# A change to a kernel

A Trainium2 kernel in raw Bass. Each change is traced through the code before it is run; then its result is given, and at the end why.

## The inputs

From the reference program:

~~~python
D_MODEL = 1024
BATCH = 1
SEQ = 128
DEPTH = 2
DEC_BATCH = 1
DEC_SEQ = 512
PAST_LEN = 128
GRID_W = 64
N_HEADS = 8
HEAD_K = 128
HEAD_V = 128
HK = N_HEADS * HEAD_K
HV = N_HEADS * HEAD_V
QKV_W = 2 * HK + HV
N_PROJ = QKV_W + HV + 4 * N_HEADS
CONV_K = 5
CHUNK = 64
POOL_WINDOWS = (2, 4, 8, 16)
N_POOL_GROUPS = 4
GC = D_MODEL // N_POOL_GROUPS
D_FF = 2816
N_EXPERTS = 8
TOP_K = 2
D_FF_E = 1408
N_DN = (DEPTH + 1) // 2
N_POOL = DEPTH // 2
N_DENSE = (DEPTH + 1) // 2
N_MOE = DEPTH // 2
ALPHA = (2.0 * DEPTH) ** 0.25
BETA_INIT = (8.0 * DEPTH) ** -0.25
EPS = 1e-6
kernel_name = 'hybrid_deltanet_pool_dit_step'
_drawn_inputs = setup_inputs
def setup_inputs(seed: int = 0) -> dict:
    key = jax.random.key(seed)
    ks = jax.random.split(key, 32)
    f32 = jnp.float32
    def nrm(k, shape, s):
        return jax.random.normal(k, shape, f32) * s
    dt = jnp.exp(jax.random.uniform(ks[12], (N_DN, 2, N_HEADS), f32, math.log(1e-3), math.log(1e-1)))
    return {
        'x_prompt': nrm(ks[0], (BATCH, SEQ, D_MODEL), 1.0),
        'x_sample': nrm(ks[1], (DEC_BATCH, DEC_SEQ, D_MODEL), 1.0),
        'state_dn': nrm(ks[2], (DEC_BATCH, N_DN, 2, N_HEADS, HEAD_K, HEAD_V), 0.1),
        'c': nrm(ks[3], (DEC_BATCH, D_MODEL), 1.0),
        'c_ctx': nrm(ks[4], (D_MODEL,), 1.0),
        'ada_w': nrm(ks[5], (DEPTH, D_MODEL, 6 * D_MODEL), 0.5 * D_MODEL ** -0.5),
        'ada_b': nrm(ks[6], (DEPTH, 6 * D_MODEL), 0.02),
        'ln_g': 1.0 + nrm(ks[7], (DEPTH, 2, D_MODEL), 0.02),
        'ln_b': nrm(ks[8], (DEPTH, 2, D_MODEL), 0.02),
        'dn_w_in': nrm(ks[9], (N_DN, D_MODEL, N_PROJ), D_MODEL ** -0.5),
        'dn_conv': nrm(ks[10], (N_DN, CONV_K, QKV_W), CONV_K ** -0.5),
        'dn_a_log': jnp.log(jax.random.uniform(ks[11], (N_DN, 2, N_HEADS), f32, 1.0, 16.0)),
        'dn_dt_bias': dt + jnp.log(-jnp.expm1(-dt)),
        'dn_norm_g': 1.0 + nrm(ks[13], (N_DN, HEAD_V), 0.02),
        'dn_w_out': nrm(ks[14], (N_DN, HV, D_MODEL), HV ** -0.5 * BETA_INIT),
        'pool_w': nrm(ks[15], (N_POOL, N_POOL_GROUPS, GC, GC), GC ** -0.5 * BETA_INIT),
        'pool_b': nrm(ks[16], (N_POOL, D_MODEL), 0.02),
        'pool_scale': 1.0 + nrm(ks[17], (N_POOL, D_MODEL), 0.02),
        'ffn_w_gu': nrm(ks[18], (N_DENSE, D_MODEL, 2 * D_FF), D_MODEL ** -0.5),
        'ffn_w_down': nrm(ks[19], (N_DENSE, D_FF, D_MODEL), D_FF ** -0.5 * BETA_INIT),
        'moe_router': nrm(ks[20], (N_MOE, D_MODEL, N_EXPERTS), D_MODEL ** -0.5),
        'moe_w_gu': nrm(ks[21], (N_MOE, N_EXPERTS, D_MODEL, 2 * D_FF_E), D_MODEL ** -0.5),
        'moe_w_down': nrm(ks[22], (N_MOE, N_EXPERTS, D_FF_E, D_MODEL), D_FF_E ** -0.5 * BETA_INIT),
    }
def setup_inputs(seed=0):
    import zlib
    import numpy as np
    out = dict(_drawn_inputs(seed))
    spreads = {}
    factors = {'state_dn': 8.0, 'dn_norm_g': 8.0, 'pool_b': 8.0, 'pool_scale': 8.0}
    for name, (base, spread) in spreads.items():
        noise = np.random.default_rng([zlib.crc32(name.encode()), seed]).standard_normal(out[name].shape)
        drawn = base * np.exp(spread * noise) if base else spread * noise
        out[name] = __import__('jax').numpy.asarray(drawn.astype(out[name].dtype))
    for name, factor in factors.items():
        out[name] = (out[name] * factor).astype(out[name].dtype)
    return out
~~~

## The kernel

This version passes the check below. Parts that the changes do not touch are left out, as marked.

~~~python
from contextlib import ExitStack
import numpy as np
import concourse.bass as bass
from concourse import mybir
F32 = mybir.dt.float32
F32R = mybir.dt.float32r
I32 = mybir.dt.int32
U32 = mybir.dt.uint32
ALU = mybir.AluOpType
ACT = mybir.ActivationFunctionType
AX = mybir.AxisListType
P = 128
D = 1024
KD = D // P
T = 5
NT = T * P
H = 8
FE = 1408
KF = FE // P
GRID_W = 64
WINDOWS = (2, 4, 8, 16)
ALPHA = (2.0 * 2) ** 0.25
EPS = 1e-6
RING = 3
LEVELS = 7
SLOTS = 18
HALVES = 4
IDENT, LT, ONES = range(3)
POOL = 3
N_CONST = POOL + 2 * len(WINDOWS)
LE, GE, GT = range(N_CONST, N_CONST + 3)
LEVEL = GT + 1
N_ALL = LEVEL + 2 * LEVELS
def shape_constants():
    r = np.arange(P)[:, None]
    c = np.arange(P)[None, :]
    m = np.zeros((P, N_ALL, P), np.float32)
    m[:, IDENT] = r == c
    m[:, LE] = r <= c
    m[:, GE] = r >= c
    m[:, LT] = r < c
    m[:, GT] = r > c
    m[:, ONES] = 1.0
    for lv in range(LEVELS):
        s = 1 << lv
        off = (r // (2 * s) == c // (2 * s)) & (r % (2 * s) >= s) & (c % (2 * s) < s)
        m[:, LEVEL + lv] = off
        m[:, LEVEL + LEVELS + lv] = off.T
    for kind, seg in enumerate((P, GRID_W)):
        for g, w in enumerate(WINDOWS):
            for t in range(P):
                base = t // seg * seg
                lo, hi = max(t - w // 2, base), min(t - w // 2 + w, base + seg)
                m[lo:hi, POOL + kind * len(WINDOWS) + g, t] = 1.0 / (hi - lo)
                m[t, POOL + kind * len(WINDOWS) + g, t] -= 1.0
    return m
class Ring:
    def __init__(self):
        self.base = 0
    def slot(self, k):
        return (self.base + k) % RING
    def loaded(self, k, i=0, per=0):
        return 32 * ((self.base + k) // RING + 1) + i * (32 * (per // RING))
    def freed(self, k, i=0, per=0):
        return 2 * (self.base + k + 1) + i * (2 * per)
def split_count(k, s, e=0):
    return 2 * k + s + 1 + 2 * RING + e * 36
def half_rows(k, s):
    return 1 if k in (14, 17) and s == 1 else 2
def backbone(nc, A, out_prompt, out_sample, out_state, mod_dram, h_dram, xs_dram, ys_dram, xpark):
    with ExitStack() as ctx:
        def sb(name, shape, dt=F32):
            return ctx.enter_context(nc.sbuf_tensor(name, shape, dt))
        def sem(name):
            return ctx.enter_context(nc.semaphore(name))
# ... lines 76 to 102 left out
        def stage():
            return ctx_all.enter_context(ExitStack())
# ... lines 105 to 109 left out
        zeros = sb("zeros", [P, D])
# ... lines 111 to 113 left out
        scratch = sb("scratch", [P, 11556])
# ... lines 115 to 137 left out
        xs_stage = x
        def carve(buf, off, n, **dims):
            ap = buf[:, off:off + n]
            if not dims:
                return ap
            names = " ".join(dims)
            return ap.rearrange(f"p ({names}) -> p {names}", **dims)
        early = xT[0:2, :, :].rearrange("p k t -> p (k t)")
        brow = early[:, 0:1536].rearrange("p (b n) -> p b n", b=3)
        mrow = early[:, 1536:3072].rearrange("p (b n) -> p b n", b=3)
        oT = carve(big, 0, H * NT, h=H, t=NT)
        vn_t = carve(big, H * NT, 3 * NT, c=3, t=NT)
        cbuf = carve(scratch, 0, 3 * 648, c=3, t=648)
        offd = carve(scratch, 0, 2 * NT, d=2, t=NT)
        cv = carve(scratch, 1944, 3 * 644, c=3, t=644)
        vt = carve(scratch, 1944, 2 * NT, d=2, t=NT)
        sq = carve(scratch, 3876, 2 * NT, d=2, t=NT)
        inv = sq
        invT = carve(scratch, 5156, 2 * NT, d=2, t=NT)
        qkT = carve(scratch, 6436, 2 * NT, d=2, t=NT)
# ... lines 158 to 161 left out
        R = gm
        rowsf = dnrows[:, :]
        ex = rowsf[:, 0:4 * NT].rearrange("p (j t) -> p j t", j=4)
        def per_tile(ap):
            return ap.rearrange("p (t c) -> p t c", t=T)
        qTk = rowsf[:, 4 * NT:6 * NT].rearrange("p (j t) -> p j t", j=2)
        modc = [modcol[:, 0, :], modcol[:, 1, :]]
        def u_all(d):
            return vt[:, d, :]
        def wT(d):
            return inv[:, d, :]
        def kdec(d):
            return ex[:, 2 * d, :]
        PP = [ctx.enter_context(nc.psum_tensor(f"pp{i}", [P, 1024], F32)) for i in range(4)]
        def bank(i):
            return PP[i // 2][:, 512 * (i % 2):512 * (i % 2) + 512]
        names = """consts_in x_in small_in cond_ps cond_ready mod_ps mod_row conv_ps conv_cols
            slot_free modcol_ps modcol_ready scp1_ready xt_ps xt_ready z_ps z_ready ab_ps gate_step
            gate_act cum_ps q_k_v_ps conv_in conv_step silu_done tok_ps sq_done v_ready ss_done rn_step
            qkn head_ps qkT_ready gram_ps gram_sb gm_ready decay_ps ex_ready a_step w_step inv_init
            off_ready vt_ps vt_sb upd_x_ps upd_y_ps inv_upd r_ready kdec_ready u_ps wt_ps u_sb wt_sb
            s_read_ps s_add_ps vn_ready o_upd s_upd sp_ready state_in state_out sqo_done sso_done
            rno_step og_step ogT_ps oT_ready res_ps res_step ln_step ln_rstd rows_in poolrows_in mrows_in
            hp_step poolT_ps poolT_sb pool_ps pool_step logit_ps route_step route_act final_out cbuf_zero
            pool_const gate_arg xs_zero slot_hi rowcount mrow1 hrow_ready h_out xs_scattered x_parked x_back hcol_ps hcol_ready rank_ps tbl_ready y_in comb_step""".split()
        S = {n: sem(n) for n in names}
        slot_loaded = [sem(f"slot_loaded{i}") for i in range(RING)]
# ... lines 189 to 191 left out
        F = [{n: sem(f"{n}{l}") for n in ("gu_ps", "sil_done", "h_done", "hT_ps", "hTh_ready", "hTl_ready",
# ... lines 193 to 195 left out
        yg_in = [sem(f"yg_in{t}") for t in range(T)]
        def cmat(m, n=0):
            buf, m = (cm, m) if m < N_CONST else (cmd, m - N_CONST)
            return buf[:, m:m + 1, :] if n else buf[:, m, :]
# ... lines 200 to 202 left out
        UNSPLIT = (ring_of[0].base, ring_of[0].base + 1)
        def hi_count(l, m, e=0):
            return (76 if l else 0) + m + 1 + e * 36
        ident = cm[:, IDENT, :]
        block = ctx.enter_context(nc.Block())
        c5 = lambda ap: ap.rearrange("p (a b) -> p a b", b=1) if False else ap
        def col_bc(ap):
            return ap.to_broadcast([P, T, P])
        def mat_bc(m):
            return cmat(m, 1).to_broadcast([P, T, P])
        AB0, SPA, SPB, G_, BETA, EG, EK, EL, BG, TMP, NA, T2 = range(12)
        def gcol(which, d, hd):
            return gates5[:, which, :, bass.ds(hd + 8 * d, 1)]
        LN_STEPS = 8
        ROUTE_SEL = 23
        @block.sync
        def _(sp):
# ... lines 220 to 224 left out
            sp.dma_start(convr[:, :], A["dn_conv"][0].rearrange("j (c p) -> (j c) p", p=P)).then_inc(S["small_in"], 16)
            def fill(k, parts, i=0, per=0, l=None):
                if l is None:
                    sp.wait_ge(S["slot_free"], ring.freed(k, i, per))
                else:
                    sp.wait_ge(slot_split[l], 2 * (k + 1) + i * (2 * per))
                for dst, src in parts(ring.slot(k)):
                    sp.dma_start(dst, src).then_inc(slot_loaded[ring.slot(k)], 16)
            def cols512(w, k0, nk, c0):
                wv = w.rearrange("(k p) n -> p k n", p=P)
                a = (nk + 1) // 2
                def parts(s):
                    return [(wring[:, s, 0:a, :], wv[:, k0:k0 + a, bass.ds(c0, 512)]),
                            (wring[:, s, a:nk, :], wv[:, k0 + a:k0 + nk, bass.ds(c0, 512)])]
                return parts
# ... lines 240 to 258 left out
                    def parts(s, c=c):
                        dst = wring[:, s, 0:2, :].rearrange("p a (b n) -> p (a b) n", n=P)
                        return [(dst[:, 4 * a:4 * a + 4, :], w_in[:, 4 * a:4 * a + 4, bass.ds(hd * P + D * c, P)])
                                for a in range(2)]
# ... lines 263 to 272 left out
                        def parts(s, j=j, w=w, a=a):
                            return [(wring[:, s, 0:4, w * u:w * u + w],
                                     gv[:, 4 * a:4 * a + 4, bass.ds(up_off[u] + 256 * j, w)]) for u in range(2)]
# ... lines 276 to 282 left out
            def read_ahead(l, w):
                for k in range(2):
                    sp.wait_ge(slot_split[l], 2 * (k + 1) + 36 * (8 if l else 2))
                    for dst, src in cols512(w, 4 * k, 4, 0)(ring.slot(k)):
                        sp.dma_start(dst, src).then_inc(slot_loaded[ring.slot(k)], 16)
                ring.base += 2
            def park(l):
                sp.wait_ge(S["slot_free"], 2 * UNSPLIT[l] + 2 * RING)
                sp.wait_ge(S["hrow_ready"], 2 * T * (1 + 2 * l))
                if l == 0:
                    sp.dma_start(h_dram.rearrange("(t p) d -> p t d", p=P), hrow[:, :, :]).then_inc(S["h_out"], 16)
                sp.dma_start(xpark.rearrange("(t p) d -> p t d", p=P), x[:, :, :]).then_inc(S["x_parked"], 16)
            def unpark(l):
                f = F[l]
                if l == 0:
                    last = 30
                else:
                    last = sp.value_load(tbl[0:1, 1, 9:10], min_val=9, max_val=SLOTS) * 2
                sp.wait_ge(f["xsT_ps"], last)
                sp.wait_ge(S["x_parked"], 16 * (l + 1))
                sp.dma_start(x[:, :, :], xpark.rearrange("(t p) d -> p t d", p=P)).then_inc(S["x_back"], 16)
# ... lines 304 to 310 left out
            def parts(s):
                dst = wring[:, s, :, :].rearrange("p a (b n) -> p (a b) n", n=256)
                return [(dst[:, 4 * a:4 * a + 4, :], wp[:, 4 * a:4 * a + 4, :]) for a in range(2)]
# ... lines 314 to 329 left out
        def _(pe):
            ring = Ring()
            pe.sem_inc(S["slot_free"], 2 * RING)
            def slot(k, i=0, per=0):
                pe.wait_ge(slot_loaded[ring.slot(k)], ring.loaded(k, i, per))
                return ring.slot(k)
            def gemm5(k, nk, lhs, c0, first, last, done, i=0, per=0, n=512, free=None):
                s = slot(k, i, per)
                for t in range(T):
                    if first and free is not None:
                        free(t)
                    for kk_ in range(nk):
                        mm = pe.matmul(bank(t)[:, 0:n], lhs(c0 + kk_, t), wring[:, s, kk_, 0:n],
                                       start=(first and kk_ == 0), stop=(last and kk_ == nk - 1))
                    if last:
                        mm.then_inc(done, 1)
                if not last:
                    mm.then_inc(S["slot_free"], 2)
# ... lines 348 to 373 left out
            def transpose_x():
                pe.wait_ge(S["x_in"], 32)
                for t in range(T):
                    if t >= 4:
                        pe.wait_ge(S["xt_ready"], 2 * (t - 3))
                    for k in range(KD):
                        mm = pe.transpose(PP[t % 4][:, k * P:(k + 1) * P], x[:, t, k * P:(k + 1) * P], ident)
                    mm.then_inc(S["xt_ps"], 1)
            pe.wait_ge(S["modcol_ready"], 2)
            transpose_x()
            def lhs_x(k, t):
                return xT[:, k, t * P:(t + 1) * P]
            def lhs_o(k, t):
                return oT[:, k, t * P:(t + 1) * P]
# ... lines 388 to 408 left out
            def tiles(j):
                return slice(j * P, (j + 1) * P)
            def mm5(dst, lhs, rhs, sig, n):
                for t in range(T):
                    mm = pe.matmul(dst[:, tiles(t)], lhs(t), rhs(t), start=True, stop=True)
                mm.then_inc(S[sig], 1)
            with pe.Fori(0, H) as hd:
# ... lines 416 to 426 left out
                for c in range(3):
                    pe.wait_ge(S["silu_done"], hd * 3 + (c + 1))
                    for t in range(T):
                        o = 0 if t == 0 else 132 + (t - 1) * P
                        mm = pe.transpose(PP[c][:, tiles(t)], cv[:, c, o:o + P], ident)
                    mm.then_inc(S["tok_ps"], 1)
                for c in range(2):
                    pe.wait_ge(S["qkn"], hd * 2 + (c + 1))
# ... lines 435 to 445 left out
                    if j >= 2:
                        pe.wait_ge(S["gram_sb"], hd * 2 + (j - 1))
                    pe.matmul(PP[j][:, 0:512], cmat(m), gm[:, j, 0:512], start=True, stop=True)
                    pe.matmul(PP[j][:, 512:NT], cmat(m), gm[:, j, 512:NT], start=True, stop=True)\
                        .then_inc(S["decay_ps"], 1)
                def vt_level(n):
                    d = n % 2
                    pe.wait_ge(S["off_ready"], hd * 14 + (n + 1))
                    if n < 2:
                        pe.wait_ge(S["inv_init"], hd * 4 + 4)
                        pe.wait_ge(S["ex_ready"], hd * 4 + 4)
                    else:
                        pe.wait_ge(S["inv_upd"], hd * 28 + 2 * (n - 1))
                    mm5(PP[d], lambda t: offd[:, d, tiles(t)], lambda t: invT[:, d, tiles(t)], "vt_ps", 1)
                def xy_level(n):
                    d = n % 2
                    pe.wait_ge(S["vt_sb"], hd * 14 + (n + 1))
                    mm5(PP[d], lambda t: inv[:, d, tiles(t)], lambda t: vt[:, d, tiles(t)], "upd_x_ps", 1)
                    mm5(PP[2 + d], lambda t: vt[:, d, tiles(t)], lambda t: inv[:, d, tiles(t)], "upd_y_ps", 1)
                for lv in range(LEVELS):
                    for d in range(2):
                        vt_level(2 * lv + d)
                    for d in range(2):
                        xy_level(2 * lv + d)
                for d in range(2):
                    pe.wait_ge(S["inv_upd"], hd * 28 + (26 + 2 * d))
                    pe.wait_ge(S["r_ready"], hd * 4 + 4)
                    mm5(PP[d], lambda t: invT[:, d, tiles(t)], lambda t: R[:, d, tiles(t)], "u_ps", 1)
                    mm5(PP[2 + d], lambda t: R[:, 2 + d, tiles(t)], lambda t: invT[:, d, tiles(t)], "wt_ps", 1)
                pe.wait_ge(S["u_sb"], hd * 2 + 2)
                pe.wait_ge(S["wt_sb"], hd * 2 + 2)
                pe.wait_ge(S["kdec_ready"], hd * 2 + 2)
                for k in range(T):
                    for d in range(2):
# ... lines 480 to 513 left out
                def xs_group(i, t, g, b):
                    pe.wait_ge(f["xTl_ready"], 2 * (i + t) + (g + 1))
                    for k in range(4):
                        mm = pe.transpose(bank(b)[:, k * P:(k + 1) * P],
                                          xs_stage[:, t, (4 * g + k) * P:(4 * g + k + 1) * P], ident)
                    mm.then_inc(f["xsT_ps"], 1)
                def h_group(q, j, t):
                    pe.wait_ge(f["h_done"], q + 1)
                    pe.wait_ge(f["hTl_ready"], q + 1)
                    for c in range(2 if j < 5 else 1):
                        mm = pe.transpose(bank(7)[:, c * P:(c + 1) * P], hbuf[:, t, c * P:(c + 1) * P], ident)
                    mm.then_inc(f["hT_ps"], 1)
                def nest(n, body, t=0):
                    body(t)
                    if t + 1 < T:
                        if isinstance(n, int):
                            nest(n, body, t + 1)
                        else:
                            with pe.If(n > t + 1):
                                nest(n, body, t + 1)
# ... lines 534 to 656 left out
        def _(pool):
# ... lines 658 to 661 left out
            def load_rows(n, layer, which, ln):
                for r in range(2):
                    pool.dma_start(rows[:, r, :], mod_dram[layer, r, which * D:(which + 1) * D].partition_broadcast(P))\
                        .then_inc(S["rows_in"], 16)
                pool.dma_start(rows[:, 2, :], A["ln_g"][layer, ln].partition_broadcast(P)).then_inc(S["rows_in"], 16)
                pool.dma_start(rows[:, 3, :], A["ln_b"][layer, ln].partition_broadcast(P)).then_inc(S["rows_in"], 16)
            def load_mod_rows(layer, sub):
                for r in range(2):
                    for i in range(2):
                        w = 3 * sub + 1 - i
                        pool.dma_start(mrows[:, 2 * i + r, :], mod_dram[layer, r, w * D:(w + 1) * D].partition_broadcast(P))\
                            .then_inc(S["mrows_in"], 16)
            def low_halves(l):
                ring_p = ring_of[l]
                def low(k, s, e=0, per=0):
                    nk = half_rows(k, s)
                    w = 256 if k in (10, 11) else 512
                    hs = (2 * k + s) % HALVES
                    pool.wait_ge(S["slot_hi"], hi_count(l, 2 * k + s, e))
                    pool.tensor_tensor(wlo[:, hs, 0:nk, 0:w], wring[:, ring_p.slot(k), 2 * s:2 * s + nk, 0:w],
                                       whi[:, hs, 0:nk, 0:w].bitcast(F32), ALU.subtract).then_inc(slot_split[l], 1)
# ... lines 683 to 691 left out
            def rstds(n):
                for t in range(T):
                    m = n * T + t
                    pool.wait_ge(S["ln_step"], (m * LN_STEPS) + 3)
                    pool.tensor_scalar(rstd[:, 0, t:t + 1], lnmv[:, t, 1:2], EPS, None, ALU.add).then_inc(S["ln_rstd"], 1)
                    pool.wait_ge(S["ln_rstd"], 2 * m + 1)
                    pool.tensor_tensor(rstd[:, 1, t:t + 1], rstd[:, 0, t:t + 1], mhalf[:, 0:1], ALU.pow).then_inc(S["ln_rstd"], 1)
# ... lines 699 to 706 left out
            zrow = zeros[:, :].rearrange("p (o d) -> p o d", o=1)
            pool.dma_start(xs_dram.rearrange("(t p) d -> p t d", p=P), zrow.to_broadcast([P, SLOTS, D])).then_inc(S["xs_zero"], 16)
            pool.dma_start(ys_dram.rearrange("(t p) d -> p t d", p=P)[:, 2 * T:, :], zrow.to_broadcast([P, SLOTS - 2 * T, D]))\
                .then_inc(S["xs_zero"], 16)
            with pool.Fori(0, H) as hd:
                pool.wait_ge(S["oT_ready"], hd + 1)
# ... lines 713 to 717 left out
                    pool.wait_ge(S["ss_done"], hd * 4 + 2 * (c + 1))
                    pool.tensor_tensor(ss[:, 4 + c, :], ss[:, 2 + c, :], mhalf[:, :], ALU.pow).then_inc(S["rn_step"], 1)
                for d in range(2):
                    for dst in (inv, invT):
                        pool.tensor_tensor(per_tile(dst[:, d, :]), mat_bc(IDENT), mat_bc(ONES), ALU.mult)\
                            .then_inc(S["inv_init"], 1)
                for n in range(2 * LEVELS):
                    lv, d = n // 2, n % 2
                    pool.wait_ge(S["a_step"], hd * 4 + (2 * d + 2))
                    if n < 2:
                        pool.wait_ge(S["conv_step"], hd * 15 + 15)
                    else:
                        pool.wait_ge(S["vt_ps"], hd * 14 + (n - 1))
                    pool.tensor_tensor(per_tile(offd[:, d, :]), per_tile(ex[:, 2 * d, :]),
                                       mat_bc(LEVEL + LEVELS * d + lv), ALU.mult).then_inc(S["off_ready"], 1)
                pool.wait_ge(S["decay_ps"], hd * 4 + 4)
                pool.wait_ge(S["v_ready"], hd + 1)
                for d in range(2):
                    pool.tensor_tensor(per_tile(R[:, d, :]), per_tile(vn_t[:, 2, :]), col_bc(gcol(BETA, d, hd)), ALU.mult)\
                        .then_inc(S["r_ready"], 1)
                for d in range(2):
                    pool.tensor_tensor(per_tile(R[:, 2 + d, :]), per_tile(vn_t[:, 1, :]), col_bc(gcol(BG, d, hd)), ALU.mult)\
                        .then_inc(S["r_ready"], 1)
                for d in range(2):
                    pool.wait_ge(S["off_ready"], hd * 14 + 14)
                    pool.tensor_tensor(per_tile(kdec(d)), per_tile(vn_t[:, 1, :]), col_bc(gcol(EK, d, hd)), ALU.mult)\
                        .then_inc(S["kdec_ready"], 1)
                pool.wait_ge(S["sso_done"], hd * 2 + 2)
                pool.tensor_tensor(ss[:, 7, :], ss[:, 6, :], mhalf[:, :], ALU.pow).then_inc(S["rno_step"], 1)
            pool.wait_ge(S["oT_ready"], H + 1)
            pool.wait_ge(S["state_out"], 32 * H + 1)
            load_rows(0, 0, 2, 0)
            load_mod_rows(0, 1)
            rstds(0)
            pool.wait_ge(S["h_out"], 16)
            pool.wait_ge(S["x_parked"], 16)
# ... lines 754 to 785 left out
            load_rows(2, 1, 2, 0)
            pool.wait_ge(S["hrow_ready"], 4 * T)
            load_mod_rows(1, 1)
            rstds(2)
            pool.wait_ge(S["tbl_ready"], 1)
            pool.wait_ge(S["hrow_ready"], 6 * T)
            pool.wait_ge(S["xs_zero"], 32)
            for t in range(T):
                for i in range(2):
                    pool.indirect_dma_start(xs_dram[:, :], bass.IndirectOffsetOnAxis(ap=pos[:, i, t:t + 1].bitcast(U32), axis=0),
                                            hrow[:, t, :], None).then_inc(S["xs_scattered"], 16)
            pool.wait_ge(S["xs_scattered"], 160)
            pool.wait_ge(S["x_parked"], 32)
# ... lines 799 to 803 left out
        def _(act):
# ... lines 805 to 836 left out
            act.activation(gates5[:, EG:EG + 3, :, :].rearrange("p s t h -> p s (t h)"), cum, ACT.Exp).then_inc(S["gate_act"], 1)
            with act.Fori(0, H) as hd:
                act.wait_ge(S["oT_ready"], hd + 1)
                for d in range(2):
                    act.dma_start(state[:, d, :], A["state_dn"][0, 0, d, bass.ds(hd, 1)].rearrange("a k v -> (a k) v"))\
                        .then_inc(S["state_in"], 16)
                act.wait_ge(S["cbuf_zero"], hd + 1)
                for c in range(3):
                    act.wait_ge(S["q_k_v_ps"], hd * 3 + (c + 1))
                    act.activation(cbuf[:, c, 2:130], PP[c][:, 0:P], ACT.Copy)
                    act.activation(cbuf[:, c, 134:646], PP[c][:, P:NT], ACT.Copy).then_inc(S["conv_in"], 1)
                for c in range(3):
                    act.wait_ge(S["conv_step"], hd * 15 + 5 * (c + 1))
                    act.activation(cv[:, c, :], cv[:, c, :], ACT.Silu).then_inc(S["silu_done"], 1)
                for c in range(2):
                    act.wait_ge(S["tok_ps"], hd * 3 + (c + 1))
                    act.activation(sq[:, c, :], PP[c][:, 0:NT], ACT.Square).then_inc(S["sq_done"], 1)
                act.wait_ge(S["tok_ps"], hd * 3 + 3)
                act.activation(vn_t[:, 2, :], PP[2][:, 0:NT], ACT.Copy).then_inc(S["v_ready"], 1)
                for c in range(2):
                    act.wait_ge(S["head_ps"], hd * 2 + (c + 1))
                    act.activation(qTk[:, c, :], PP[c][:, 0:NT], ACT.Copy).then_inc(S["qkT_ready"], 1)
                for c, dst in enumerate((kk, qk)):
                    act.wait_ge(S["gram_ps"], hd * 2 + (c + 1))
                    act.activation(dst, PP[2 + c][:, 0:NT], ACT.Copy).then_inc(S["gram_sb"], 1)
                for j in range(4):
                    act.wait_ge(S["decay_ps"], hd * 4 + (j + 1))
                    act.activation(ex[:, j, :], PP[j][:, 0:NT], ACT.Exp).then_inc(S["ex_ready"], 1)
                for n in range(2 * LEVELS):
                    d = n % 2
                    act.wait_ge(S["vt_ps"], hd * 14 + (n + 1))
                    act.activation(vt[:, d, :], PP[d][:, 0:NT], ACT.Copy).then_inc(S["vt_sb"], 1)
                for d in range(2):
                    act.wait_ge(S["u_ps"], hd * 2 + (d + 1))
                    act.activation(u_all(d), PP[d][:, 0:NT], ACT.Copy).then_inc(S["u_sb"], 1)
                    act.wait_ge(S["wt_ps"], hd * 2 + (d + 1))
                    act.activation(wT(d), PP[2 + d][:, 0:NT], ACT.Copy).then_inc(S["wt_sb"], 1)
                for d in range(2):
                    act.wait_ge(S["s_add_ps"], hd * 10 + (d + 1))
                    act.wait_ge(S["state_out"], hd * 32 + 1)
                    act.activation(state_new[:, d, :], bank(4 * d + 2)[:, 0:P], ACT.Copy).then_inc(S["sp_ready"], 1)
                for d in range(2):
                    act.wait_ge(S["sp_ready"], hd * 2 + (d + 1))
                    act.dma_start(out_state[0, 0, d, bass.ds(hd, 1)].rearrange("a k v -> (a k) v"), state_new[:, d, :])\
                        .then_inc(S["state_out"], 16)
                act.wait_ge(S["o_upd"], hd * 19 + 19)
                act.activation(invT[:, 0, :], oacc, ACT.Square).then_inc(S["sqo_done"], 1)
                act.wait_ge(S["ogT_ps"], hd + 1)
                act.activation(oT[:, bass.ds(hd, 1), :].rearrange("p a t -> p (a t)"), PP[0][:, 0:NT], ACT.Copy)\
                    .then_inc(S["oT_ready"], 1)
            act.wait_ge(S["state_out"], 32 * H + 1)
            def slot_row(tile):
                return tile.with_bounds(min_val=0, max_val=SLOTS - 1) * P
            def ffn(l):
                f = F[l]
                def load_tokens(n, c):
                    with act.Fori(0, n) as t:
                        src = xs_dram[bass.ds(slot_row(c + t), P), :] if l else h_dram[bass.ds(t * P, P), :]
                        act.dma_start(xs_stage[:, bass.ds(t, 1), :].rearrange("p a d -> p (a d)"), src)\
                            .then_inc(f["xs_in"], 16)
                def xs_high(i, t, g, b):
                    act.wait_ge(f["xsT_ps"], 2 * (i + t) + (g + 1))
                    act.activation(xTh[:, 4 * g:4 * g + 4, t * P:(t + 1) * P],
                                   bank(b).rearrange("p (k t) -> p k t", k=4), ACT.Copy).then_inc(f["xTh_ready"], 1)
                def h_high(q0, n, j):
                    nk = 2 if j < 5 else 1
                    with act.Fori(0, n) as t:
                        act.wait_ge(f["hT_ps"], q0 + t + 1)
                        act.activation(hTh[:, 2 * j:2 * j + nk, bass.ds(t * P, P)],
                                       bank(7)[:, 0:nk * P].rearrange("p (k t) -> p k t", k=nk), ACT.Copy)\
                            .then_inc(f["hTh_ready"], 1)
                def silus(q0, n, j):
                    w = 256 if j < 5 else 128
                    for t in range(T):
                        b = t if j % 2 == 0 or t > 1 else 5 + t
                        def one(t=t, b=b):
                            act.wait_ge(f["gu_ps"], q0 + (t + 1))
                            act.activation(hbuf[:, t, 0:w], bank(b)[:, 0:w], ACT.Silu).then_inc(f["sil_done"], 1)
                        if t == 0 or l == 0:
                            one()
                        else:
                            with act.If(n > t):
                                one()
# ... lines 920 to 922 left out
                        def one(t=t, b=b):
                            act.wait_ge(f["down_ps"], c * 2 + n * a + (t + 1))
                            act.wait_ge(f["y_out"], (c * 2 + n * a) * 16 + 1)
                            act.activation(ybuf[:, t, :], bank(b), ACT.Copy).then_inc(f["y_copied"], 1)
                            act.wait_ge(f["y_copied"], c * 2 + n * a + (t + 2))
                            act.dma_start(ys_dram[bass.ds(slot_row(c + t), P), 512 * a:512 * a + 512], ybuf[:, t, :])\
                                .then_inc(f["y_out"], 16)
# ... lines 930 to 987 left out
        def _(dve):
# ... lines 989 to 1024 left out
            def gstep(ins):
                step[0] += 1
                ins.then_inc(S["gate_step"], 1)
                dve.wait_ge(S["gate_step"], step[0])
# ... lines 1029 to 1045 left out
            with dve.Fori(0, H) as hd:
                dve.wait_ge(S["oT_ready"], hd + 1)
                for c in range(3):
                    dve.wait_ge(S["conv_in"], hd * 3 + (c + 1))
                    for j in range(5):
# ... lines 1051 to 1053 left out
                        else:
                            dve.wait_ge(S["conv_step"], hd * 15 + (5 * c + j))
                            ins = dve.scalar_tensor_tensor(cv[:, c, :], cbuf[:, c, j:j + 644], wcol, cv[:, c, :],
                                                           ALU.mult, ALU.add)
                        ins.then_inc(S["conv_step"], 1)
                for c in range(2):
                    dve.wait_ge(S["sq_done"], hd * 2 + (c + 1))
                    dve.tensor_reduce(ss[:, c, :], per_tile(sq[:, c, :]), AX.X, ALU.add).then_inc(S["ss_done"], 1)
                    dve.wait_ge(S["ss_done"], hd * 4 + (2 * c + 1))
                    dve.tensor_scalar(ss[:, 2 + c, :], ss[:, c, :], EPS, float(P) if c == 0 else 1.0, ALU.add, ALU.mult)\
# ... lines 1064 to 1070 left out
                for d in range(2):
                    dve.wait_ge(S["ex_ready"], hd * 4 + (2 * d + 1))
                    a = ex[:, 2 * d, :]
                    dve.tensor_tensor(a, a, kk, ALU.mult).then_inc(S["a_step"], 1)
                    dve.wait_ge(S["a_step"], hd * 4 + (2 * d + 1))
                    dve.tensor_tensor(per_tile(a), per_tile(a), col_bc(gcol(BETA, d, hd)), ALU.mult).then_inc(S["a_step"], 1)
                for d in range(2):
                    dve.wait_ge(S["ex_ready"], hd * 4 + (2 * d + 2))
                    w = ex[:, 2 * d + 1, :]
                    dve.tensor_tensor(w, w, qk, ALU.mult).then_inc(S["w_step"], 1)
                    dve.wait_ge(S["w_step"], hd * 4 + (2 * d + 1))
                    dve.tensor_tensor(per_tile(qkT[:, d, :]), per_tile(w), mat_bc(GE if d else LE), ALU.mult)\
                        .then_inc(S["w_step"], 1)
                dve.wait_ge(S["a_step"], hd * 4 + 4)
                dve.memset(oacc, 0.0).then_inc(S["o_upd"], 1)
                for n in range(2 * LEVELS):
                    d = n % 2
                    dve.wait_ge(S["upd_x_ps"], hd * 14 + (n + 1))
                    if n < 2:
                        dve.wait_ge(S["inv_init"], hd * 4 + 4)
                    else:
                        dve.wait_ge(S["inv_upd"], hd * 28 + 2 * (n - 1))
                    dve.tensor_tensor(invT[:, d, :], invT[:, d, :], PP[d][:, 0:NT], ALU.subtract).then_inc(S["inv_upd"], 1)
                    dve.wait_ge(S["upd_y_ps"], hd * 14 + (n + 1))
                    dve.tensor_tensor(inv[:, d, :], inv[:, d, :], PP[2 + d][:, 0:NT], ALU.subtract).then_inc(S["inv_upd"], 1)
                n_o = 1
                for k in range(T):
                    for d in range(2):
                        t = k if d == 0 or k == 0 else T - k
                        tt = slice(t * P, (t + 1) * P)
                        if k:
                            dve.wait_ge(S["s_read_ps"], hd * 8 + (2 * (k - 1) + d + 1))
                            dve.wait_ge(S["u_sb"], hd * 2 + 2)
                            dve.tensor_tensor(vnew[:, d, :], u_all(d)[:, tt], bank(4 * d)[:, 0:P], ALU.subtract)\
                                .then_inc(S["vn_ready"], 1)
# ... lines 1106 to 1126 left out
                dve.wait_ge(S["sqo_done"], hd + 1)
                dve.tensor_reduce(ss[:, 6, :], per_tile(invT[:, 0, :]), AX.X, ALU.add).then_inc(S["sso_done"], 1)
                dve.wait_ge(S["sso_done"], hd * 2 + 1)
                dve.tensor_scalar(ss[:, 6, :], ss[:, 6, :], 1.0 / P, EPS, ALU.mult, ALU.add).then_inc(S["sso_done"], 1)
# ... lines 1131 to 1134 left out
                dve.tensor_tensor(per_tile(og), per_tile(og),
                                  ngb[:, :].rearrange("p (o c) -> p o c", o=1).to_broadcast([P, T, P]), ALU.mult)\
                    .then_inc(S["og_step"], 1)
                dve.wait_ge(S["og_step"], hd * 3 + 2)
                dve.tensor_tensor(per_tile(og), per_tile(og), acc[:, :, bass.ds(hd * P, P)], ALU.mult)\
                    .then_inc(S["og_step"], 1)
                dve.wait_ge(S["off_ready"], hd * 14 + 14)
                dve.wait_ge(S["vt_ps"], hd * 14 + 14)
                dve.memset(cbuf, 0.0).then_inc(S["cbuf_zero"], 1)
            def layer_norm(n):
                for t in range(T):
                    base = (n * T + t) * LN_STEPS
                    xt = x[:, t, :]
                    ready(n, t)
                    for a in range(2):
                        dve.bn_stats(lnst[:, t, a, :], x[:, t, 512 * a:512 * a + 512]).then_inc(S["ln_step"], 1)
                    dve.wait_ge(S["ln_step"], base + 2)
                    dve.bn_aggr(lnmv[:, t, :], lnst[:, t, :, :].rearrange("p a b -> p (a b)")).then_inc(S["ln_step"], 1)
                    dve.wait_ge(S["ln_step"], base + 3)
                    dve.wait_ge(S["ln_rstd"], 2 * (n * T + t) + 2)
                    dve.tensor_scalar(xt, xt, lnmv[:, t, 0:1], rstd[:, 1, t:t + 1], ALU.subtract, ALU.mult)\
                        .then_inc(S["ln_step"], 1)
                    dve.wait_ge(S["ln_step"], base + 4)
                    dve.tensor_tensor(xt, xt, rows[:, 2, :], ALU.mult).then_inc(S["ln_step"], 1)
                    dve.wait_ge(S["ln_step"], base + 5)
                    dve.tensor_tensor(xt, xt, rows[:, 3, :], ALU.add).then_inc(S["ln_step"], LN_STEPS - 5)
            res_n = [0]
            def ready(n, t):
                dve.wait_ge(S["res_step"], res_after[n])
            res_after = {}
            def rstep(ins):
                res_n[0] += 1
                ins.then_inc(S["res_step"], 1)
                return res_n[0]
# ... lines 1169 to 1179 left out
            def rwait(ins):
                dve.wait_ge(S["res_step"], rstep(ins))
# ... lines 1182 to 1199 left out
                def high(k, s, e=0, per=0):
                    nk = half_rows(k, s)
                    w = 256 if k in (10, 11) else 512
                    hs = (2 * k + s) % HALVES
                    if s == 0:
                        dve.wait_ge(slot_loaded[ring_v.slot(k)], ring_v.loaded(k, e, per))
                    dve.tensor_copy(whi[:, hs, 0:nk, 0:w], wring[:, ring_v.slot(k), 2 * s:2 * s + nk, 0:w])\
                        .then_inc(S["slot_hi"], 1)
# ... lines 1208 to 1229 left out
                def xs_low(i, t, g, b):
                    dve.wait_ge(f["xTh_ready"], 2 * (i + t) + (g + 2))
                    dst = (slice(None), slice(4 * g, 4 * g + 4), slice(t * P, (t + 1) * P))
                    dve.tensor_tensor(xTl[dst], bank(b).rearrange("p (k t) -> p k t", k=4), xTh[dst].bitcast(F32),
                                      ALU.subtract).then_inc(f["xTl_ready"], 1)
                def h_low(q0, n, j):
                    nk = 2 if j < 5 else 1
                    with dve.Fori(0, n) as t:
                        dve.wait_ge(f["hTh_ready"], q0 + t + 2)
                        dve.tensor_tensor(hTl[:, 2 * j:2 * j + nk, bass.ds(t * P, P)],
                                          bank(7)[:, 0:nk * P].rearrange("p (k t) -> p k t", k=nk),
                                          hTh[:, 2 * j:2 * j + nk, bass.ds(t * P, P)].bitcast(F32), ALU.subtract)\
                            .then_inc(f["hTl_ready"], 1)
# ... lines 1243 to 1246 left out
                        def one(t=t, b=b):
                            dve.wait_ge(f["sil_done"], q0 + (t + 1))
                            dve.tensor_tensor(hbuf[:, t, 0:w], hbuf[:, t, 0:w], bank(b)[:, w:2 * w], ALU.mult)\
                                .then_inc(f["h_done"], 1)
# ... lines 1251 to 1330 left out
            def rts(ins):
                step[0] += 1
                ins.then_inc(S["route_step"], 1)
                dve.wait_ge(S["route_step"], step[0])
# ... lines 1335 to 1392 left out
_INS = ["x_prompt", "x_sample", "state_dn", "c", "c_ctx", "ada_w", "ada_b", "ln_g", "ln_b", "dn_w_in", "dn_conv",
        "dn_a_log", "dn_dt_bias", "dn_norm_g", "dn_w_out", "pool_w", "pool_b", "pool_scale", "ffn_w_gu",
        "ffn_w_down", "moe_router", "moe_w_gu", "moe_w_down"]
def kernel(**inputs):
# ... lines 1397 to 1401 left out
    for name in _INS:
        arrays[f"in_{name}"] = _np.ascontiguousarray(inputs[name])
        A[name] = nc.dram_tensor(f"in_{name}", arrays[f"in_{name}"].shape, F32, kind="ExternalInput").ap()
    arrays["in_consts"] = shape_constants()
    A["consts"] = nc.dram_tensor("in_consts", arrays["in_consts"].shape, F32, kind="ExternalInput").ap()
    outs = [nc.dram_tensor(n, s, F32, kind="ExternalOutput").ap()
            for n, s in (("y_prompt", (1, P, D)), ("y_sample", (1, 4 * P, D)), ("new_state", (1, 1, 2, H, P, P)))]
    scratch = [nc.dram_tensor(n, s, F32, kind="Internal").ap()
# ... lines 1410 to 1415 left out
~~~

## The check

Each version is built for the chip and then run in the instruction-level simulator with its race detector on. The run must end, and the outputs must be finite and agree with the reference within bounds. A version can fail by a data race, a semaphore race, a deadlock, NaN or inf, wrong values, a read of memory that it has not written, or a refusal by the build. The simulator fills memory that was never written with NaN and refuses most reads of bytes that still belong to an earlier tile. The race detector takes semaphore waits and drains, with what follows from them, as order. Queue order serves between TensorE's matmuls and transposes, except in the row-tile case below; on another engine it does not order a compute instruction's write after an earlier compute instruction's read, whatever the distance. It also counts as data races, when nothing orders them, two engines on one PSUM bank and 32-partition quadrant, reads included; two matmuls from different row tiles of one tiling mode into one bank and quadrant; and two Pool instructions in which different Q7 cores both read or both write the same 16 partitions, the cores being counted from each operand's start partition. A wait on an engine's compute instruction covers its earlier compute instructions. Most reads of SBUF or PSUM bytes last written under another tensor's name are refused, padding included.

## Change 1, to the kernel above

~~~diff
--- before.py
+++ after.py
@@ -30,7 +30,7 @@
 N_CONST = POOL + 2 * len(WINDOWS)
 LE, GE, GT = range(N_CONST, N_CONST + 3)
 LEVEL = GT + 1
-N_ALL = LEVEL + 2 * LEVELS
+N_ALL = LEVEL + LEVELS
 def shape_constants():
     r = np.arange(P)[:, None]
     c = np.arange(P)[None, :]
@@ -43,9 +43,10 @@
     m[:, ONES] = 1.0
     for lv in range(LEVELS):
         s = 1 << lv
-        off = (r // (2 * s) == c // (2 * s)) & (r % (2 * s) >= s) & (c % (2 * s) < s)
-        m[:, LEVEL + lv] = off
-        m[:, LEVEL + LEVELS + lv] = off.T
+        i = np.arange(P // 2)[None, :]
+        same = r // (2 * s) == i // s
+        m[:, LEVEL + lv, :P // 2] = -1.0 * (same & (r % (2 * s) < s))
+        m[:, LEVEL + lv, P // 2:] = -1.0 * (same & (r % (2 * s) >= s))
     for kind, seg in enumerate((P, GRID_W)):
         for g, w in enumerate(WINDOWS):
             for t in range(P):
@@ -148,7 +149,6 @@
         oT = carve(big, 0, H * NT, h=H, t=NT)
         vn_t = carve(big, H * NT, 3 * NT, c=3, t=NT)
         cbuf = carve(scratch, 0, 3 * 648, c=3, t=648)
-        offd = carve(scratch, 0, 2 * NT, d=2, t=NT)
         cv = carve(scratch, 1944, 3 * 644, c=3, t=644)
         vt = carve(scratch, 1944, 2 * NT, d=2, t=NT)
         sq = carve(scratch, 3876, 2 * NT, d=2, t=NT)
@@ -179,7 +179,7 @@
             slot_free modcol_ps modcol_ready scp1_ready xt_ps xt_ready z_ps z_ready ab_ps gate_step
             gate_act cum_ps q_k_v_ps conv_in conv_step silu_done tok_ps sq_done v_ready ss_done rn_step
             qkn head_ps qkT_ready gram_ps gram_sb gm_ready decay_ps ex_ready a_step w_step inv_init
-            off_ready vt_ps vt_sb upd_x_ps upd_y_ps inv_upd r_ready kdec_ready u_ps wt_ps u_sb wt_sb
+            vt_zero vt_ps vt_sb upd_x_ps upd_y_ps inv_upd r_ready kdec_ready u_ps wt_ps u_sb wt_sb
             s_read_ps s_add_ps vn_ready o_upd s_upd sp_ready state_in state_out sqo_done sso_done
             rno_step og_step ogT_ps oT_ready res_ps res_step ln_step ln_rstd rows_in poolrows_in mrows_in
             hp_step poolT_ps poolT_sb pool_ps pool_step logit_ps route_step route_act final_out cbuf_zero
@@ -210,6 +210,16 @@
             return ap.to_broadcast([P, T, P])
         def mat_bc(m):
             return cmat(m, 1).to_broadcast([P, T, P])
+        def half_of(buf, d, lv, h, t=None):
+            s = 1 << lv
+            if t is None:
+                return buf[:, d, :].rearrange("p (t b h s) -> p t b h s", t=T, h=2, s=s)[:, :, :, h, :]
+            return buf[:, d, t * P:(t + 1) * P].rearrange("p (b h s) -> p b h s", h=2, s=s)[:, :, h, :]
+        def half_ps(b, t, lv):
+            s = 1 << lv
+            if t is None:
+                return bank(b)[:, 0:T * 64].rearrange("p (t b s) -> p t b s", t=T, s=s)
+            return bank(b)[:, 64 * t:64 * t + 64].rearrange("p (b s) -> p b s", s=s)
         AB0, SPA, SPB, G_, BETA, EG, EK, EL, BG, TMP, NA, T2 = range(12)
         def gcol(which, d, hd):
             return gates5[:, which, :, bass.ds(hd + 8 * d, 1)]
@@ -449,26 +459,37 @@
                     pe.matmul(PP[j][:, 512:NT], cmat(m), gm[:, j, 512:NT], start=True, stop=True)\
                         .then_inc(S["decay_ps"], 1)
                 def vt_level(n):
-                    d = n % 2
-                    pe.wait_ge(S["off_ready"], hd * 14 + (n + 1))
+                    lv, d = n // 2, n % 2
                     if n < 2:
                         pe.wait_ge(S["inv_init"], hd * 4 + 4)
                         pe.wait_ge(S["ex_ready"], hd * 4 + 4)
+                        pe.wait_ge(S["a_step"], hd * 4 + 4)
                     else:
-                        pe.wait_ge(S["inv_upd"], hd * 28 + 2 * (n - 1))
-                    mm5(PP[d], lambda t: offd[:, d, tiles(t)], lambda t: invT[:, d, tiles(t)], "vt_ps", 1)
+                        pe.wait_ge(S["inv_upd"], hd * 26 + 2 * (n - 1))
+                    for t in range(T):
+                        mm = pe.matmul(half_ps(2 * d, t, lv), ex[:, 2 * d, tiles(t)], half_of(invT, d, lv, 1 - d, t),
+                                       start=True, stop=True)
+                    mm.then_inc(S["vt_ps"], 1)
                 def xy_level(n):
-                    d = n % 2
+                    lv, d = n // 2, n % 2
                     pe.wait_ge(S["vt_sb"], hd * 14 + (n + 1))
-                    mm5(PP[d], lambda t: inv[:, d, tiles(t)], lambda t: vt[:, d, tiles(t)], "upd_x_ps", 1)
-                    mm5(PP[2 + d], lambda t: vt[:, d, tiles(t)], lambda t: inv[:, d, tiles(t)], "upd_y_ps", 1)
+                    for t in range(T):
+                        mm = pe.matmul(half_ps(2 * d, t, lv), inv[:, d, tiles(t)], half_of(vt, d, lv, 1 - d, t),
+                                       start=True, stop=True)
+                    mm.then_inc(S["upd_x_ps"], 1)
+                    if lv < LEVELS - 1:
+                        pe.wait_ge(S["vt_zero"], hd * 14 + (n + 1))
+                        for t in range(T):
+                            mm = pe.matmul(half_ps(4 + 2 * d, t, lv), vt[:, d, tiles(t)], half_of(inv, d, lv, d, t),
+                                           start=True, stop=True)
+                        mm.then_inc(S["upd_y_ps"], 1)
                 for lv in range(LEVELS):
                     for d in range(2):
                         vt_level(2 * lv + d)
                     for d in range(2):
                         xy_level(2 * lv + d)
                 for d in range(2):
-                    pe.wait_ge(S["inv_upd"], hd * 28 + (26 + 2 * d))
+                    pe.wait_ge(S["inv_upd"], hd * 26 + (25 + d))
                     pe.wait_ge(S["r_ready"], hd * 4 + 4)
                     mm5(PP[d], lambda t: invT[:, d, tiles(t)], lambda t: R[:, d, tiles(t)], "u_ps", 1)
                     mm5(PP[2 + d], lambda t: R[:, 2 + d, tiles(t)], lambda t: invT[:, d, tiles(t)], "wt_ps", 1)
@@ -721,15 +742,15 @@
                     for dst in (inv, invT):
                         pool.tensor_tensor(per_tile(dst[:, d, :]), mat_bc(IDENT), mat_bc(ONES), ALU.mult)\
                             .then_inc(S["inv_init"], 1)
-                for n in range(2 * LEVELS):
+                for n in range(2 * (LEVELS - 1)):
                     lv, d = n // 2, n % 2
-                    pool.wait_ge(S["a_step"], hd * 4 + (2 * d + 2))
                     if n < 2:
-                        pool.wait_ge(S["conv_step"], hd * 15 + 15)
+                        pool.wait_ge(S["tok_ps"], hd * 3 + 3)
                     else:
-                        pool.wait_ge(S["vt_ps"], hd * 14 + (n - 1))
-                    pool.tensor_tensor(per_tile(offd[:, d, :]), per_tile(ex[:, 2 * d, :]),
-                                       mat_bc(LEVEL + LEVELS * d + lv), ALU.mult).then_inc(S["off_ready"], 1)
+                        pool.wait_ge(S["upd_y_ps"], hd * 12 + (n - 1))
+                    z = zeros[:, 0:T * 64].rearrange("p (t b s) -> p t b s", t=T, s=1 << lv)
+                    pool.tensor_tensor(half_of(vt, d, lv, d), z, z, ALU.mult).then_inc(S["vt_zero"], 1)
+                pool.sem_inc(S["vt_zero"], 2)
                 pool.wait_ge(S["decay_ps"], hd * 4 + 4)
                 pool.wait_ge(S["v_ready"], hd + 1)
                 for d in range(2):
@@ -739,11 +760,12 @@
                     pool.tensor_tensor(per_tile(R[:, 2 + d, :]), per_tile(vn_t[:, 1, :]), col_bc(gcol(BG, d, hd)), ALU.mult)\
                         .then_inc(S["r_ready"], 1)
                 for d in range(2):
-                    pool.wait_ge(S["off_ready"], hd * 14 + 14)
+                    pool.wait_ge(S["vt_ps"], hd * 14 + 14)
                     pool.tensor_tensor(per_tile(kdec(d)), per_tile(vn_t[:, 1, :]), col_bc(gcol(EK, d, hd)), ALU.mult)\
                         .then_inc(S["kdec_ready"], 1)
                 pool.wait_ge(S["sso_done"], hd * 2 + 2)
                 pool.tensor_tensor(ss[:, 7, :], ss[:, 6, :], mhalf[:, :], ALU.pow).then_inc(S["rno_step"], 1)
+            pool.wait_ge(S["xs_zero"], 32)
             pool.wait_ge(S["oT_ready"], H + 1)
             pool.wait_ge(S["state_out"], 32 * H + 1)
             load_rows(0, 0, 2, 0)
@@ -789,7 +811,6 @@
             rstds(2)
             pool.wait_ge(S["tbl_ready"], 1)
             pool.wait_ge(S["hrow_ready"], 6 * T)
-            pool.wait_ge(S["xs_zero"], 32)
             for t in range(T):
                 for i in range(2):
                     pool.indirect_dma_start(xs_dram[:, :], bass.IndirectOffsetOnAxis(ap=pos[:, i, t:t + 1].bitcast(U32), axis=0),
@@ -840,7 +861,7 @@
                 for d in range(2):
                     act.dma_start(state[:, d, :], A["state_dn"][0, 0, d, bass.ds(hd, 1)].rearrange("a k v -> (a k) v"))\
                         .then_inc(S["state_in"], 16)
-                act.wait_ge(S["cbuf_zero"], hd + 1)
+                act.wait_ge(S["cbuf_zero"], 1)
                 for c in range(3):
                     act.wait_ge(S["q_k_v_ps"], hd * 3 + (c + 1))
                     act.activation(cbuf[:, c, 2:130], PP[c][:, 0:P], ACT.Copy)
@@ -862,10 +883,6 @@
                 for j in range(4):
                     act.wait_ge(S["decay_ps"], hd * 4 + (j + 1))
                     act.activation(ex[:, j, :], PP[j][:, 0:NT], ACT.Exp).then_inc(S["ex_ready"], 1)
-                for n in range(2 * LEVELS):
-                    d = n % 2
-                    act.wait_ge(S["vt_ps"], hd * 14 + (n + 1))
-                    act.activation(vt[:, d, :], PP[d][:, 0:NT], ACT.Copy).then_inc(S["vt_sb"], 1)
                 for d in range(2):
                     act.wait_ge(S["u_ps"], hd * 2 + (d + 1))
                     act.activation(u_all(d), PP[d][:, 0:NT], ACT.Copy).then_inc(S["u_sb"], 1)
@@ -1083,16 +1100,31 @@
                         .then_inc(S["w_step"], 1)
                 dve.wait_ge(S["a_step"], hd * 4 + 4)
                 dve.memset(oacc, 0.0).then_inc(S["o_upd"], 1)
-                for n in range(2 * LEVELS):
-                    d = n % 2
-                    dve.wait_ge(S["upd_x_ps"], hd * 14 + (n + 1))
+                def mask_v(n):
+                    lv, d = n // 2, n % 2
+                    m = cmat(LEVEL + lv, 1)[:, :, 64 * d:64 * d + 64].rearrange("p o (b s) -> p o b s", s=1 << lv)
+                    dve.wait_ge(S["vt_ps"], hd * 14 + (n + 1))
                     if n < 2:
-                        dve.wait_ge(S["inv_init"], hd * 4 + 4)
-                    else:
-                        dve.wait_ge(S["inv_upd"], hd * 28 + 2 * (n - 1))
-                    dve.tensor_tensor(invT[:, d, :], invT[:, d, :], PP[d][:, 0:NT], ALU.subtract).then_inc(S["inv_upd"], 1)
-                    dve.wait_ge(S["upd_y_ps"], hd * 14 + (n + 1))
-                    dve.tensor_tensor(inv[:, d, :], inv[:, d, :], PP[2 + d][:, 0:NT], ALU.subtract).then_inc(S["inv_upd"], 1)
+                        dve.wait_ge(S["tok_ps"], hd * 3 + 3)
+                    dve.tensor_tensor(half_of(vt, d, lv, 1 - d), half_ps(2 * d, None, lv),
+                                      m.to_broadcast([P, T, 64 >> lv, 1 << lv]), ALU.mult).then_inc(S["vt_sb"], 1)
+                def update(n):
+                    lv, d = n // 2, n % 2
+                    for psum, dst, b, h in (("upd_x_ps", invT, 2 * d, 1 - d), ("upd_y_ps", inv, 4 + 2 * d, d)):
+                        if lv == LEVELS - 1 and dst is inv:
+                            continue
+                        dve.wait_ge(S[psum], hd * (14 if dst is invT else 12) + (n + 1))
+                        if n < 2:
+                            dve.wait_ge(S["inv_init"], hd * 4 + 4)
+                        else:
+                            dve.wait_ge(S["inv_upd"], hd * 26 + 2 * (n - 1))
+                        cols = half_of(dst, d, lv, h)
+                        dve.tensor_tensor(cols, cols, half_ps(b, None, lv), ALU.add).then_inc(S["inv_upd"], 1)
+                for lv in range(LEVELS):
+                    for d in range(2):
+                        mask_v(2 * lv + d)
+                    for d in range(2):
+                        update(2 * lv + d)
                 n_o = 1
                 for k in range(T):
                     for d in range(2):
@@ -1138,9 +1170,6 @@
                 dve.wait_ge(S["og_step"], hd * 3 + 2)
                 dve.tensor_tensor(per_tile(og), per_tile(og), acc[:, :, bass.ds(hd * P, P)], ALU.mult)\
                     .then_inc(S["og_step"], 1)
-                dve.wait_ge(S["off_ready"], hd * 14 + 14)
-                dve.wait_ge(S["vt_ps"], hd * 14 + 14)
-                dve.memset(cbuf, 0.0).then_inc(S["cbuf_zero"], 1)
             def layer_norm(n):
                 for t in range(T):
                     base = (n * T + t) * LN_STEPS
~~~

### Trace

1. The diff in order.
- `N_ALL` drops from `LEVEL + 14` to `LEVEL + 7`. Each level mask is now -1/0, with columns 0:64 for d=0 and 64:128 for d=1.
- `offd` (scratch 0..1280, over `cbuf`) goes. `off_ready` is replaced by `vt_zero`.
- `half_of` and `half_ps` are new strided views; the PSUM views use banks 0, 2, 4 and 6.
- PE: `vt_level` multiplies by unmasked `ex`, and `xy_level` works on half the columns. The last `upd_y` is dropped, and `inv_upd` counts 26 per head.
- Pool: zeroing of half of `vt` replaces the `offd` products, followed by `sem_inc(vt_zero, 2)`. `kdec` waits on `vt_ps`, and the `xs_zero` wait moves up.
- ACT: `cbuf_zero` is waited at 1, and the `vt` copies are removed.
- DVE: `mask_v` and `update` replace the subtracts, and the per-head `cbuf` memset is removed.

2. Algebra, d=0, s=1<<lv. Before, `vt = (A*M)^T invT`, with M keeping r in the upper and c in the lower half of a 2s block. `invT` is block diagonal at s, so only upper columns j survive, and `A^T invT[:, h=1]` sums r over j's own s-block. The unmasked product differs only in rows c outside the lower half of the same 2s block. Compact column i has block `i // s`, and the mask keeps `r // (2*s) == i // s` with `r % (2*s) < s`: exactly those rows, negated. For d=1, columns 64:128 keep `r % (2*s) >= s` and h = 0. At s=64, b is 1 and i//64 = 0, which is correct.

3. `invT` columns h=1-d gain `inv^T(-vt)`; other columns of `vt` were zero before, so nothing is lost. `inv` gains `(-vt)^T inv` on columns h=d, because the nonzero rows of `vt` meet `inv` only there. Full `vt` is the stationary operand, so its columns h=d must be zero; Pool writes those. Skipping `inv` at level 6 is harmless, since `u` and `wt` read `invT`, and `wT(d)` then overwrites `inv`.

4. Shapes. `half_of(..., t)` gives [128, 64/s, s] for matmul. The whole version is [128, 5, 64/s, s], at most three free dimensions, and t and b merge because 128 = (64/s)·2s. `half_ps` covers 5·64 = 320 fp32 of a 512-word bank. `mask_v` and `update` take one PSUM input each on VectorE; Pool touches SBUF only. `start=True` on five disjoint column groups accumulates nothing. All legal.

5. Counts. `inv_upd`: levels 0..5 give 4 each, 24; level 6 gives 2; total 26. `vt_level(2)` waits 2, after both parts of `update(0)`; n=7 waits 12; n=13 waits 24, after `update(11)`. The final products wait 25 and 26, hence each direction's last `invT` update. `upd_y_ps` is 12 per head, and Pool's n=2 waits 1, n=11 waits 10. `vt_ps` and `upd_x_ps` remain 14.

6. Do PE and DVE or ACT meet in a bank? `vt(0)` writes bank 0 after `ex_ready` 4, so the ACT exps are finished. Level 1 `vt(2)` writes bank 0 after `update(0)` has read banks 0 and 4. `xy(2)` overwrites bank 0 after `vt_sb` 3, when `mask_v(2)` has read it. At the end `u` for d=0 writes banks 0 and 1 while `update(13)` may read bank 2: different banks. PP[1] waits 26. No collision.

7. `vt` lies over `cv`. Pool's n<2 zeroing and `mask_v` both wait `tok_ps` 3 of the head, when the transposes of `cv` are done; `silu_done` precedes those and DVE's convolution precedes that, so last head's `u_all` reads are covered too. Later, Pool n=2 waits for `upd_y` of n=0, so PE has finished with the old `vt`, and PE had waited on both writers. `mask_v(2)` waits `vt_ps` 3, which follows PE's wait on Pool's n=0 zeroing, so the overlapping bytes are ordered. Within a level, Pool and DVE write disjoint columns.

8. The source `zeros` belongs to its own tensor, and Pool already issued DMAs from it before the loop. Its fill lies in omitted lines; no printed line puts another write before the loop. The earlier `xs_zero` wait depends only on those DMAs, so it adds no cycle.

9. Is `pool.sem_inc(S["vt_zero"], 2)` safe? It follows the n=11 product with no wait on that product. The Trainium skill's PSUM page says a sequencer-only increment is no completion signal. If this one overtakes, ten finished zeroings plus 2 give 12, meeting PE's waits of 11 and 12 early. Whether `sem_inc` takes effect at sequencer level or behind the engine's earlier work is not printed. Under the check's rule a wait on an engine's compute instruction covers its earlier compute instructions, and all 14 counts come from Pool's single stream, so the simulator would order them. In time, PE reaches `upd_y(10)` only after two DVE updates, a matmul and a mask, while the n=10 zeroing can start at `upd_y(8)`. The next head's wait of 15 needs 14 plus its own first product. The doubt remains but is not established as a failure.

10. The removed `cbuf` memset: with `offd` gone, ACT rewrites only columns 2:130 and 134:646, so the pads keep the initial zeros. The removed memset waited for `offd`'s last users only, which suggests no other tenant of scratch 0..1944; lines 158 to 161 are unseen. Did `cbuf_zero` at hd+1 order the previous convolution's reads before ACT's writes? ACT itself waited `conv_step` hd*15+15 in the previous head, so that order stands.

11. Other removed waits. Pool's `a_step` wait moves to PE as `a_step` 4 before reading `ex`. `kdec` overwrites `ex[:, 2*d, :]` after `vt_ps` 14, PE's last read of it. The R writes over `gm` still wait `decay_ps` 4 and `v_ready`; Pool's `upd_y_ps` waits also imply that DVE passed `a_step` and `w_step`. ACT overwrites `vt` and `inv` after `u_ps` and `wt_ps`, behind every reader and writer.

12. Deadlock? PE `upd_y(0)` needs `vt_zero` 1 and `vt_sb` 1. Pool's first zeroing needs only earlier phases; DVE's mask needs `vt_ps`. DVE does mask 0, mask 1, update 0, update 1 while PE does vt 0, vt 1, xy 0, xy 1: consistent. At level 6 no side expects `upd_y`.

13. Weighing. Values, counts, banks and aliases close as far as the printed lines show. The riskiest new access is PE's full read of `vt` in `upd_y`, closed by `pe.wait_ge(S["vt_zero"], hd * 14 + (n + 1))` with the `vt_sb` wait. The one open weakness is the untied `sem_inc`, which would appear as a semaphore race if modelled as overtaking. A pass is the likelier forecast.

Verdict before the run: it passes the check (chance of passing: 71 in 100).

### Result

The version failed with a semaphore race.

~~~text
SemaphoreRace: PE (I-1560) waits for semaphore $141 vt_zero >= 11, which can be met by Pool (I-6001) (incremented it to 11) and also by Pool (I-6006) (incremented it to 14): on hardware the wait may pass after either.
~~~

## Trying a fix

Step 9 names this fault: Pool's increment to 14 (I-6006) is `pool.sem_inc(S["vt_zero"], 2)`, untied to the products, so it can meet PE's `>= 11` (I-1560) before I-6001. Only the stride of 14 needs it; counting twelve per head removes it.

~~~diff
--- before.py
+++ after.py
@@ -479,5 +479,5 @@
                     mm.then_inc(S["upd_x_ps"], 1)
                     if lv < LEVELS - 1:
-                        pe.wait_ge(S["vt_zero"], hd * 14 + (n + 1))
+                        pe.wait_ge(S["vt_zero"], hd * 12 + (n + 1))
                         for t in range(T):
                             mm = pe.matmul(half_ps(4 + 2 * d, t, lv), vt[:, d, tiles(t)], half_of(inv, d, lv, d, t),
@@ -751,5 +751,4 @@
                     z = zeros[:, 0:T * 64].rearrange("p (t b s) -> p t b s", t=T, s=1 << lv)
                     pool.tensor_tensor(half_of(vt, d, lv, d), z, z, ALU.mult).then_inc(S["vt_zero"], 1)
-                pool.sem_inc(S["vt_zero"], 2)
                 pool.wait_ge(S["decay_ps"], hd * 4 + 4)
                 pool.wait_ge(S["v_ready"], hd + 1)
~~~

Twelve products per head now supply every count of `vt_zero`, and PE waits for `hd * 12 + 1` to `hd * 12 + 12`, so each wait counts the zeroing it needs. Later products come from the same Pool stream, and the message does not name the product between its two increments. The new risk is only the stride, which matches `upd_y_ps`. A fault in a later head or an unseen alias could still have been hidden, so a pass is likely but not certain. Chance of passing: 86 in 100.

The patched version passed the check.

The run confirms the cause and that the counts of twelve close it under the check; the patched version was not run on a chip. The patch cures the fault: every count of `vt_zero` now comes from a finished zeroing. It adds no wait and gives up no overlap and no part of the change. The printed `pe.sem_inc(S["slot_free"], 2 * RING)` comes before the printed products, so it is not the same slip.

## Why change 1 failed

The deciding rule is in the Trainium skill's PSUM page: the sequencer runs semaphore ops after waiting only for dispatch of earlier instructions; an increment attached to an engine instruction fires on its completion. Before the change, `off_ready` got all fourteen counts per head from products. On a chip the failing version lets PE read unzeroed columns of `vt` and corrupt `inv`; whether the timing ever does so was not run.

The trace in hindsight. Step 9 found the line and the arithmetic, then closed it wrongly. It said that whether `sem_inc` acts at sequencer level "is not printed", though the page it cited lists semaphore ops as sequencer-only. It also applied "a wait on an engine's compute instruction covers its earlier compute instructions" to an increment that is not an engine instruction, and concluded that "the simulator would order them".

Its timing argument, that the n=10 zeroing can start at `upd_y(8)`, shows only a probable early finish, not an order. Pool's last wait before the `sem_inc`, `upd_y_ps` 10, is met by PE's work for n=9, which comes before the wait in question, and no printed Pool line waits on `vt_zero`. The bare increment is thus ordered neither after PE's wait nor after all the increments that the wait counts.

Step 13 called PE's full read of `vt` "closed by" the `vt_zero` wait, the very wait that the bare increment can meet early for n=10 and n=11. It carried the doubt as a conditional and forecast a pass.

To carry over. When a bare `sem_inc` pads a semaphore that engine instructions also raise, add it to the count with every product that no wait orders before it unfinished, and see whether any wait is then met early; program order behind those products is not completion. Such an increment is safe where it is ordered after the wait, or after the increments that the wait counted.
